# A change to a kernel

A Trainium2 kernel in raw Bass. Each change is traced through the code before it is run; then its result is given, and at the end why.

## The inputs

From the reference program:

~~~python
D_MODEL = 1024
BATCH = 1
SEQ = 256
DEPTH = 2
GRID_W = 64
CTX_LEN = 256
RMS_EPS = 1e-6
N_MOD = 9
FFN_HIDDEN = 2816
GM_GROUPS = 4
GM_WIDTH = 512
GM_CHUNK = 128
DN_HEADS = 4
DN_HEAD_DIM = 128
DN_WIDTH = DN_HEADS * DN_HEAD_DIM
DN_CONV = 5
DN_CHUNK = 64
MLA_HEADS = 8
MLA_NOPE = 64
MLA_ROPE = 32
MLA_QK = MLA_NOPE + MLA_ROPE
MLA_V = 64
MLA_WIDTH = MLA_HEADS * MLA_V
MLA_Q_LORA = 384
MLA_KV_LORA = 256
Q_BLOCK = 128
ROPE_BASE = 10000.0
N_BRANCH = 3
IN_SPLITS = (2 * GM_WIDTH, 3 * DN_WIDTH, DN_WIDTH, 4 * DN_HEADS, MLA_Q_LORA, MLA_KV_LORA + MLA_ROPE, N_BRANCH * D_MODEL)
IN_WIDTH = sum(IN_SPLITS)
kernel_name = 'hybrid_gmlp_deltanet_mla_prefix_dit'
_drawn_inputs = setup_inputs
def setup_inputs(seed: int = 0) -> dict:
    key = jax.random.key(seed)
    keys = iter(jax.random.split(key, 48))
    f32 = jnp.float32
    L, D = DEPTH, D_MODEL
    def nrm(shape, scale):
        return jax.random.normal(next(keys), shape, f32) * scale
    def gain(shape):
        return 1.0 + 0.05 * jax.random.normal(next(keys), shape, f32)
    dt = jnp.exp(jax.random.uniform(next(keys), (L, 2, DN_HEADS), f32, math.log(1e-3), math.log(1e-1)))
    a_log = jnp.log(jax.random.uniform(next(keys), (L, 2, DN_HEADS), f32, 1.0, 16.0))
    return {
        'x': nrm((BATCH, SEQ, D), 1.0),
        'c': nrm((BATCH, D), 1.0),
        'ctx': nrm((BATCH, CTX_LEN, D), 1.0),
        'c_ctx': nrm((D,), 1.0),
        'ada_w': nrm((L, D, N_MOD * D), D ** -0.5),
        'ada_b': nrm((L, N_MOD * D), 0.02),
        'ffn1_norm': gain((L, D)),
        'ffn1_w_gu': nrm((L, D, 2 * FFN_HIDDEN), D ** -0.5),
        'ffn1_w_down': nrm((L, FFN_HIDDEN, D), FFN_HIDDEN ** -0.5),
        'mix_norm': gain((L, D)),
        'w_in': nrm((L, D, IN_WIDTH), D ** -0.5),
        'gm_ln': gain((L, GM_WIDTH)),
        'gm_ws': nrm((L, GM_GROUPS, GM_CHUNK, GM_CHUNK), GM_CHUNK ** -0.5),
        'gm_bs': 1.0 + nrm((L, GM_GROUPS, GM_CHUNK), 0.1),
        'dn_conv': nrm((L, DN_CONV, 3 * DN_WIDTH), DN_CONV ** -0.5),
        'dn_a_log': a_log,
        'dn_dt_bias': jnp.log(jnp.expm1(dt)),
        'dn_out_norm': gain((L, DN_HEAD_DIM)),
        'mla_q_norm': gain((L, MLA_Q_LORA)),
        'mla_w_uq': nrm((L, MLA_Q_LORA, MLA_HEADS * MLA_QK), MLA_Q_LORA ** -0.5),
        'mla_kv_norm': gain((L, MLA_KV_LORA)),
        'mla_w_ukv': nrm((L, MLA_KV_LORA, MLA_HEADS * (MLA_NOPE + MLA_V)), MLA_KV_LORA ** -0.5),
        'mla_qk_norm_q': gain((L, MLA_QK)),
        'mla_qk_norm_k': gain((L, MLA_QK)),
        'w_branch_gm': nrm((L, GM_WIDTH, D), GM_WIDTH ** -0.5),
        'w_branch_dn': nrm((L, DN_WIDTH, D), DN_WIDTH ** -0.5),
        'w_branch_mla': nrm((L, MLA_WIDTH, D), MLA_WIDTH ** -0.5),
        'w_out': nrm((L, D, D), D ** -0.5),
        'ffn2_norm': gain((L, D)),
        'ffn2_w_gu': nrm((L, D, 2 * FFN_HIDDEN), D ** -0.5),
        'ffn2_w_down': nrm((L, FFN_HIDDEN, D), FFN_HIDDEN ** -0.5),
    }
def setup_inputs(seed=0):
    import zlib
    import numpy as np
    out = dict(_drawn_inputs(seed))
    spreads = {}
    factors = {'gm_ln': 3.185,
     'dn_out_norm': 3.54,
     'mla_q_norm': 8.0,
     'mla_kv_norm': 7.604,
     'mla_qk_norm_q': 8.0,
     'mla_qk_norm_k': 8.0}
    for name, (base, spread) in spreads.items():
        noise = np.random.default_rng([zlib.crc32(name.encode()), seed]).standard_normal(out[name].shape)
        drawn = base * np.exp(spread * noise) if base else spread * noise
        out[name] = jnp.asarray(drawn.astype(out[name].dtype))
    for name, factor in factors.items():
        out[name] = (out[name] * factor).astype(out[name].dtype)
    return out
~~~

## The kernel

This version passes the check below. Parts that the changes do not touch are left out, as marked.

~~~python
from contextlib import ExitStack
import numpy as np
import concourse.bass as bass
from concourse import mybir
F32 = mybir.dt.float32
F32R = mybir.dt.float32r
ACT = mybir.ActivationFunctionType
ALU = mybir.AluOpType
AX = mybir.AxisListType
P = 128
D = 1024
DC = D // P
SEQ = 256
CTX = 256
T = SEQ + CTX
DEPTH = 2
FFN = 2816
FC = FFN // P
EPS = 1e-6
GMW = 512
GMC = GMW // P
HEADS = 4
MH = 8
NOPE = 64
ROPE = 32
QK = NOPE + ROPE
LQ = 384
LKV = 256
GRID_W = 64
LEVELS = 7
UNIT = 256
PANEL = 8 * UNIT
RING = 3
HALF = PANEL // 2
HALVES = 3
ADA_PANELS = 36
ADA_FIRST = 8
ADA_PAIR = 2
PAR = {}
# ... lines 40 to 45 left out
NPAR = _at
CST = {}
# ... lines 48 to 52 left out
NCST = _at
def constants():
    c = np.zeros((P, NCST), np.float32)
    def put(name, a, rows=slice(0, P)):
        at, n = CST[name]
        c[rows, at:at + n] = a.reshape(a.shape[0], n)
# ... lines 59 to 93 left out
    def rows(w, cols):
        w = w[:, cols]
        return w.reshape(w.shape[0] // P, P, w.shape[1]).transpose(1, 0, 2)
    def half(a):
        if pending:
            out.append(np.concatenate([pending.pop(), a.reshape(P, -1)], axis=1))
        else:
            pending.append(a.reshape(P, -1))
    def put(*parts):
        assert not pending
        panel = np.zeros((P, PANEL), np.float32)
        at = 0
        for part in parts:
            flat = part.reshape(P, -1)
            panel[:, at:at + flat.shape[1]] = flat
            at += flat.shape[1]
        out.append(panel)
    def chunk(w, c0):
        a = rows(w, slice(c0, c0 + P))
        full = np.zeros((P, 8, P), np.float32)
        full[:, :a.shape[1], :a.shape[2]] = a
        half(full)
    def std(w, c0):
        chunk(w, c0)
        chunk(w, c0 + P)
    def ada_half(l, n):
        p, part = divmod(n, 2)
        half(rows(inp["ada_w"][l][part * 512:(part + 1) * 512], slice(p * UNIT, (p + 1) * UNIT)))
    def ada(l, p):
        ada_half(l, 2 * p)
        ada_half(l, 2 * p + 1)
# ... lines 125 to 194 left out
    def feat(v):
        return v.reshape(-1, P).T
    for l in range(DEPTH):
        def put(name, a, rows=slice(0, P)):
            at, n = PAR[name]
            out[rows, l, at:at + n] = a.reshape(a.shape[0], n)
# ... lines 201 to 212 left out
def modulation_params(inp):
    both = [np.concatenate([inp["ada_b"][l], inp["ffn1_norm"][l], inp["mix_norm"][l], inp["ffn2_norm"][l]])
            for l in range(DEPTH)]
    return np.stack(both).reshape(DEPTH, 96, P).transpose(2, 0, 1)
def panel_kinds():
    out, start = ["split"] * ADA_FIRST, {}
    def ffn(l, f, carry):
        start[l, "gu", f] = len(out)
        out.extend(["split"] * (FC // 2 * (2 + ADA_PAIR * carry)))
        start[l, "down", f] = len(out)
        out.extend(["split"] * (12 + 6 * carry))
# ... lines 224 to 237 left out
KINDS, START = panel_kinds()
N_PANELS = len(KINDS)
def product_owners():
    number, owner = {}, []
    def add(key, who):
        number[key] = len(owner)
        owner.append(who)
# ... lines 245 to 292 left out
def backbone(nc, wts, par_d, cst_d, mod_d, x_d, c_d, out_d, dbg=None):
    number, owner, counts = product_owners()
    split_before = np.cumsum([0] + [k != "raw" for k in KINDS]).tolist()
    with ExitStack() as ctx:
        def sb(name, shape, dt=F32):
            return ctx.enter_context(nc.sbuf_tensor(name, shape, dt))
        def sem(name):
            return ctx.enter_context(nc.semaphore(name))
# ... lines 301 to 317 left out
        SLOT = T * 4
        ARENA = 48 * SLOT
        base = -(-nc.sbuf_base // 32) * 32
        sb("arena", [P, 48 * T])
        def at(name, slot, n, dt=F32):
            return nc.alloc_sbuf_tensor_at(name, [P, n, T], dt, offset=base + slot * SLOT)
# ... lines 324 to 330 left out
        def view(at, n, w=T):
            return work[:, at * T:at * T + n * w].rearrange("p (n w) -> p n w", w=w)
# ... lines 333 to 348 left out
        S = view(16, 2)
        E = view(18, 2)
        EG = view(20, 2)
        att = view(22, 2)
        mt = view(24, 2)
        ml = view(26, 2)
        X = view(28, 2)
        XT = view(30, 2)
        Y = view(32, 2)
        gB = view(34, 2)
        vnew, nwT, kd, kg = mt, X, Y, gB
        vT = view(32, 2)
        acc = view(30, 2)
        CONV = 16 * T
# ... lines 363 to 385 left out
        bank = [ctx.enter_context(nc.psum_tensor(f"bank{i}", [P, 512], F32)) for i in range(8)]
        def C(name, rows=slice(0, P)):
            at, n = CST[name]
            return cst[rows, at:at + n]
        def par_of(name, a=0, b=None, rows=slice(0, P)):
            at, n = PAR[name]
            return par[rows, at + a:at + (n if b is None else b)]
        ident, ones = C("ident"), C("ones")
        tail = slice(NOPE, QK)
        def heads(ap):
            return ap.rearrange("p (h c) -> p h c", h=HEADS)
        cond_in = sem("cond_in")
        inputs_in = sem("inputs_in")
# ... lines 399 to 443 left out
        att_pt = sem("att_pt")
        att_o = sem("att_o")
        att_y = sem("att_y")
        conv_done = sem("conv_done")
        conv_silu = sem("conv_silu")
        tok_t = sem("tok_t")
        tok_c = sem("tok_c")
        dt_ready = sem("dt_ready")
        dt_ln = sem("dt_ln")
        g_ready = sem("g_ready")
        dpe = [sem(f"delta_product{d}") for d in range(2)]
        dact = [sem(f"delta_act{d}") for d in range(2)]
        ddve = [sem(f"delta_dve{d}") for d in range(2)]
        dpool = [sem(f"delta_pool{d}") for d in range(2)]
        decays_spread = [sem(f"decays_spread{d}") for d in range(2)]
        m_ready = sem("m_ready")
        yb_ready = sem("yb_ready")
        eps_ready = sem("eps_ready")
        act_step = sem("act_step")
        dve_step = sem("dve_step")
        pool_step = sem("pool_step")
        out_done = sem("out_done")
        ATT = [0, 4 * MH]
        S_BANKS = (0, 1, 4, 5)
        class Steps:
            def __init__(self, eng, s):
                self.eng, self.s, self.n = eng, s, 0
            def __call__(self, ins):
                ins.then_inc(self.s, 1)
                self.n += 1
                return self.n
            def wait(self, n=None):
                self.eng.wait_ge(self.s, self.n if n is None else n)
        def unit_plan():
            plan, n, m = {}, 0, 0
            def add(key, k):
                nonlocal n, m
                plan[key] = (n, m, k)
                n += 1
                m += k
# ... lines 484 to 498 left out
        def width(l):
            return T if l + 1 < DEPTH else SEQ
        def halves(nt):
            return [(0, slice(0, SEQ)), (1, slice(SEQ, T))][:nt // SEQ]
        def count_after(q, who):
            return counts[who][q + 1]
        def wait_drained(eng, key):
            q = number[key] if isinstance(key, tuple) else key
            eng.wait_ge(drained[owner[q]], count_after(q, owner[q]))
        def wait_product(eng, key):
            eng.wait_ge(prod, number[key] + 1)
        def bank_of(key):
            return bank[number[key] % 4]
        ORDER = [[2, 3, 0, 1], [3, 2, 1, 0]]
        D_PE, D_ACT, D_DVE, D_POOL = 18, 11, 16, 6
        block = ctx.enter_context(nc.Block())
        def half_source(slot, part):
            at = slot * PANEL + part * HALF
            return ring[:, at:at + HALF]
        class Splits:
            def __init__(self, one):
                self.one, self.n, self.r, self.per = one, 0, 0, 0
            def next(self, count=1):
                for _ in range(count):
                    while self.n < N_PANELS and KINDS[self.n] == "raw":
                        self.n += 1
                    if self.n >= N_PANELS:
                        return
                    self.one(self.n, split_before[self.n], self.r, self.per)
                    self.n += 1
            def past(self, start, half):
                self.upto(START[start] + half // 2 + 2)
            def upto(self, n):
                while self.n < min(n, N_PANELS):
                    if KINDS[self.n] == "raw":
                        self.n += 1
                    else:
                        self.next()
# ... lines 537 to 559 left out
            sp.wait_ge(out_done, 16 * DC)
        @block.gpsimd
        def _(pool):
            pool.memset(eps, EPS).then_inc(eps_ready, 1)
            pool.wait_ge(inputs_in, 16 * (DC + 2))
            for l in range(DEPTH):
                pool.wait_ge(att_y, ATT[l] + width(l) // P * MH)
                for a in (0, 258):
                    last = pool.memset(convin[:, :, :, a:a + 2], 0.0)
                last.then_inc(pads, 1)
                for j in range(4):
                    it = l * 4 + j
                    for n in range(1, LEVELS):
                        for d in range(2):
                            if n == 1:
                                pool.wait_ge(ddve[d], it * D_DVE + 4)
                            elif n == 2:
                                pool.wait_ge(ddve[d], it * D_DVE + 5)
                            else:
                                pool.wait_ge(dpe[d], it * D_PE + 2 + 2 * (n - 2))
                            dst = (ml if n % 2 == 0 else E)[:, d, :]
                            mask = C("level")[:, n * P:(n + 1) * P].unsqueeze(1).to_broadcast([P, HEADS, P])
                            pool.tensor_tensor(heads(dst), heads(mt[:, d, :]), mask, ALU.mult).then_inc(dpool[d], 1)
        @block.scalar
        def _(act):
            step = Steps(act, act_step)
            def round_panel(n, sb, r, per):
                for part in range(2):
                    b = 2 * sb + part
                    if part == 0:
                        act.wait_ge(panel_in[n % RING], 16 * (n // RING + 1) + r * (16 * per // RING))
                    if b >= HALVES:
                        act.wait_ge(half_used, b - HALVES + 1 + r * (2 * per))
                    act.activation(w_hi[:, b % HALVES, :], half_source(n % RING, part), ACT.Copy).then_inc(hi_ready, 1)
            splits = Splits(round_panel)
            def ada_copy(l, p, r=0, per=0):
                g = ADA_PANELS * l + p
                act.wait_ge(ada_product, g + 1 + r * per)
                if g:
                    act.wait_ge(ada_done, g + r * per)
                act.activation(ada_rows[:, :], bank[6][0:4, 0:UNIT], ACT.Copy).then_inc(ada_copied, 1)
            def square(key, k, src, rows=slice(0, P), w=T, buf=sq):
                n, m, _ = units[key]
                m += k
                if m >= 4:
                    act.wait_ge(summed, m - 3)
                act.activation(buf[rows, m % 4, 0:w], src, ACT.Square).then_inc(squares, 1)
            def root(key, size, w=T, rows=slice(0, P)):
                n, m, k = units[key]
                act.wait_ge(summed, m + k)
                if n >= 2:
                    act.wait_ge(scaled, n - 1)
                act.activation(rt[rows, n % 2, 0:w], bank[4 + n % 2][rows, 0:w], ACT.Sqrt, bias=eps[rows, :],
                               scale=1.0 / size).then_inc(roots, 1)
# ... lines 614 to 630 left out
            def ffn(l, f, w, carry):
# ... lines 632 to 636 left out
                def pair(i, loop=None):
                    r = 0 if loop is None else loop
                    more = r * body
                    def rounded(c):
                        act.wait_ge(drained["v"], v0 + 2 * i + c + 1 + 2 * more)
                        dst = flat[:, bass.ds(more * (2 * T) + (2 * i + c) * T, w)] if loop is not None else h_hi[:, 2 * i + c, 0:w]
                        act.activation(dst, sg[:, c, 0:w], ACT.Copy).then_inc(hidden_rounded, 1)
                    def gate(c):
                        act.wait_ge(prod, q0 + 1 + 4 * i + c + 4 * more)
                        if i:
                            act.wait_ge(hidden_ready, h0 + 2 * i + c - 1 + 2 * more)
                        act.activation(sg[:, c, 0:w], bank[(q0 + c) % 4][:, 0:w], ACT.Silu).then_inc(drained["a"], 1)
# ... lines 649 to 700 left out
            for l in range(DEPTH):
# ... lines 702 to 768 left out
                for i in range(nt * MH + 2):
                    if i < nt * MH:
# ... lines 771 to 774 left out
                        if a >= 4:
                            act.wait_ge(att_t, a - 3)
                        act.activation(pr[:, s, keys], bank[S_BANKS[s]][:, keys], ACT.Exp,
                                       scale=QK ** -0.5, bias=nb[:, s:s + 1],
                                       accum_out=rs[:, s:s + 1]).then_inc(att_exp, 1)
# ... lines 780 to 788 left out
                act.wait_ge(par_in, 16 * (l + 1))
                act.activation(t1, t1, ACT.Exp, scale=-1.0)
                act.activation(beta, gab[:, :, 8:16], ACT.Exp, scale=-1.0)
                step(act.activation(expa, par_of("a_log"), ACT.Exp))
                step.wait()
                act.activation(t1, t1, ACT.Ln, bias=ones[:, 0:1]).then_inc(dt_ln, 1)
                def conv_in(c):
                    key = (l, "qkv", c)
                    if c % 2 == 0:
                        splits.upto(START[l, "qkv"] + c // 2 + 2)
                    wait_product(act, key)
                    if 12 * l + c >= 3:
                        act.wait_ge(conv_done, 12 * l + c - 2)
                    act.activation(convin[:, c % 3, :, 2:258],
                                   bank_of(key)[:, :].rearrange("p (s w) -> p s w", s=2),
                                   ACT.Copy).then_inc(drained["a"], 1)
                def conv_out(c):
                    act.wait_ge(conv_done, 12 * l + c + 1)
                    dst = qT[:, c, :] if c < 4 else kT[:, c - 4, :] if c < 8 else vT[:, c % 2, :]
                    if c >= 10:
                        act.wait_ge(tok_t, 8 * l + c - 9)
                    act.activation(dst, acc[:, c % 2, :], ACT.Silu).then_inc(conv_silu, 1)
                def tok_copy(i):
                    act.wait_ge(tok_t, 8 * l + i + 1)
                    dst = (vtok if i < 4 else ktok)[:, :, (i % 4) * P:(i % 4 + 1) * P]
                    act.activation(dst, bank[6][:, :].rearrange("p (t c) -> p t c", t=4),
                                   ACT.Copy).then_inc(tok_c, 1)
                conv_in(0)
# ... lines 817 to 828 left out
                    if i > 0:
                        root((l, "qk", i - 1), 1.0)
                    if 2 <= i <= 5:
                        tok_copy(2 + i)
                    if i >= 5:
                        c = i - 5
                        if c == 1:
                            splits.upto(START[l, "z"] + 2)
                        elif c == 3:
                            splits.upto(START[l, "z"] + 3)
                        wait_product(act, (l, "z", c))
                        act.activation(sq[:, c, 0:w], bank_of((l, "z", c))[:, 0:w], ACT.Silu).then_inc(drained["a"], 1)
                for j in range(4):
                    it = l * 4 + j
                    for d in range(2):
                        A = bank[3 * d]
                        act.wait_ge(ddve[d], it * D_DVE + 1)
                        act.activation(E[:, d, :], E[:, d, :], ACT.Exp).then_inc(dact[d], 1)
                        act.activation(EG[:, d, :], A[:, :], ACT.Exp).then_inc(dact[d], 1)
                        act.wait_ge(ddve[d], it * D_DVE + 2)
                        act.activation(egam[:, d, :], gamc[:, d, :], ACT.Exp)
                        act.activation(kds[:, d, :], kds[:, d, :], ACT.Exp).then_inc(dact[d], 1)
                    for n in range(LEVELS):
                        for d in range(2):
                            act.wait_ge(dpe[d], it * D_PE + (3 if n == 0 else 2 + 2 * n))
                            act.activation((X if n == 0 else Y)[:, d, :], bank[3 * d][:, :],
                                           ACT.Copy).then_inc(dact[d], 1)
                    for d in range(2):
                        act.wait_ge(dpe[d], it * D_PE + 16)
                        act.activation(nwT[:, d, :], bank[3 * d][:, :], ACT.Copy, scale=-1.0).then_inc(dact[d], 1)
                for d in range(2):
                    act.wait_ge(ddve[d], (l * 4 + 4) * D_DVE)
                for i in range(4):
                    square((l, "o", i), 0, yb[:, i, 0:w], w=w, buf=o_sq)
                for i in range(4):
# ... lines 864 to 890 left out
        def _(pe):
            class Weights:
                def __init__(self):
                    self.n, self.part, self.r, self.per = 0, 0, 0, 0
                    self.release, self.left, self.following = None, None, None
                    self.unreported, self.owed, self.count = 0, 0, 0
                def raw(self):
                    n = self.n
                    assert KINDS[n] == "raw"
                    pe.wait_ge(panel_in[n % RING], 16 * (n // RING + 1))
                    self.n += 1
                    self.left, self.release = self.release, None
                    self.following = n % RING
                    self.owed = 0
                    return ring[:, n % RING * PANEL:(n % RING + 1) * PANEL]
# ... lines 906 to 922 left out
                def both(self):
                    assert self.part == 0
                    first = self.half()
                    left, owed = self.left, self.owed
                    second = self.half()
                    self.left, self.owed, self.unreported = left, owed, 2
                    return first, second
                def used(self, ins):
                    self.count += 1
                    if self.left is not None:
                        ins.then_inc(panel_left[self.left], 1)
                        self.left = None
                    elif self.owed and self.count > 1:
                        ins.then_inc(half_used, 1)
                        self.owed -= 1
                    if self.following is not None:
                        self.release, self.following = self.following, None
                    return ins
            weights = Weights()
            def free_bank(key):
                q = number[key]
                if q >= 4:
                    wait_drained(pe, q - 4)
            def product(out, parts, signal):
                for n, (lhsT, rhs) in enumerate(parts):
                    last = weights.used(pe.matmul(out, lhsT, rhs, start=n == 0, stop=n == len(parts) - 1))
                if signal is not None:
                    last.then_inc(signal, 1)
            def split_matmul(out, lhs, rhs, start, stop):
                for n, (a, b) in enumerate(((0, 0), (1, 0), (0, 1))):
                    last = weights.used(pe.matmul(out, lhs[a], rhs[b], start=start and n == 0, stop=stop and n == 2))
                return last
            def ada_turn(l, p, r=0, per=0):
                pe.wait_ge(ada_copied, ADA_PANELS * l + p + 1 + r * per)
                for c in range(2):
                    at = 2 * (2 * p + c)
                    out = bank[7][:, at:at + 2] if isinstance(r, int) else bank[7][:, bass.ds(r * (4 * per) + at, 2)]
                    last = pe.matmul(out, ada_rows[:, c * P:(c + 1) * P], C("fold", slice(0, 4)), start=True,
                                     stop=True)
                last.then_inc(ada_done, 1)
# ... lines 963 to 976 left out
            def sums(key, w=T, buf=sq):
                n, m, count = units[key]
                if n >= 2:
                    pe.wait_ge(roots, n - 1)
                for k in range(count):
                    pe.wait_ge(squares, m + k + 1)
                    pe.matmul(bank[4 + n % 2][:, 0:w], ones, buf[:, (m + k) % 4, 0:w],
                              start=k == 0, stop=k == count - 1).then_inc(summed, 1)
            def std(keys, w, src, ready, base):
                for c, key in enumerate(keys):
                    w2 = weights.half()
                    free_bank(key)
                    for k in range(DC):
                        if ready is not None:
                            pe.wait_ge(ready, base + k + 1)
                        last = split_matmul(bank_of(key)[:, 0:w], [x[:, k, :] for x in w2],
                                            [x[:, k, 0:w] for x in src], k == 0, k == DC - 1)
                    ready = None
                    last.then_inc(prod, 1)
            def head_sum(key, hd, w=T):
                n, m, count = units[key]
                if hd == 0:
                    pe.wait_ge(roots, n - 1)
                pe.wait_ge(squares, m + hd + 1)
                pe.matmul(bank[4 + n % 2][0:32, 0:w], C("pick", slice(0, QK))[:, 31 - hd:63 - hd],
                          sq[0:QK, (m + hd) % 4, 0:w], start=hd == 0, stop=hd == count - 1).then_inc(summed, 1)
            def streamed(outs, w, src, ready, base):
                for c, w2 in enumerate(weights.both()):
                    outs[c] = (outs[c], w2)
                for k in range(DC):
                    pe.wait_ge(ready, base + k + 1)
                    for out, w2 in outs:
                        last = split_matmul(out, [x[:, k, :] for x in w2], [x[:, k, 0:w] for x in src], k == 0,
                                            k == DC - 1)
                        if k == DC - 1:
                            last.then_inc(prod, 1)
# ... lines 1013 to 1096 left out
            for l in range(DEPTH):
# ... lines 1098 to 1157 left out
                def rotate_q(hd):
                    wait_drained(pe, (l, "q_spread", hd))
                    if hd or l:
                        pe.wait_ge(q_ready, MH * l + hd)
                    pe.matmul(bank[6][tail, 0:SEQ], C("rot", tail), qq[tail, hd, 0:SEQ], start=True,
                              stop=True).then_inc(q_rot, 1)
                pe.wait_ge(krw_ready, l + 1)
                pe.wait_ge(scaled, units[(l, "cq")][0] + 1)
                def spread(kind, w):
                    n = units[(l, kind)][0]
                    pe.wait_ge(inverted, 2 * l + 1 + (kind == "q"))
                    for hd in range(MH):
                        key = (l, kind + "_spread", hd)
                        free_bank(key)
                        pe.matmul(bank_of(key)[:, 0:w], ident[0:MH, hd:hd + 1].to_broadcast([MH, P]),
                                  rt[0:MH, n % 2, 0:w], start=True, stop=True).then_inc(prod, 1)
                        if kind == "q" and hd:
                            rotate_q(hd - 1)
# ... lines 1176 to 1189 left out
                for i in range(na + 3):
# ... lines 1191 to 1198 left out
                    if 1 < i <= na + 1:
# ... lines 1200 to 1204 left out
                        for n in range(nk):
                            last = pe.transpose(bank[2 + a % 2][:, n * P:(n + 1) * P], pr[:, a % 4, n * P:(n + 1) * P],
                                                ident)
                        last.then_inc(att_t, 1)
                    if i > 2:
# ... lines 1210 to 1222 left out
                def turn(i, src):
                    if 8 * l + i:
                        pe.wait_ge(tok_c, 8 * l + i)
                    for t in range(4):
                        last = pe.transpose(bank[6][:, t * P:(t + 1) * P], src[:, t * P:(t + 1) * P], ident)
                    last.then_inc(tok_t, 1)
                for p in range(6):
# ... lines 1230 to 1244 left out
                for j in range(4):
                    it = l * 4 + j
                    tiles = [ORDER[d][j] for d in range(2)]
                    def each(what, d):
                        for hd in range(HEADS):
                            last = what(hd, slice(hd * P, (hd + 1) * P), slice(tiles[d] * P, (tiles[d] + 1) * P))
                        last.then_inc(dpe[d], 1)
                    def mm(out, lhsT, rhs, start=True, stop=True):
                        return pe.matmul(out, lhsT, rhs, start=start, stop=stop)
                    for d in range(2):
                        pe.wait_ge(decays_spread[d], it + 1)
                        if it:
                            pe.wait_ge(ddve[d], it * D_DVE - 1)
                        mm(bank[6][:, 4 * d:4 * d + 4], C("upto" if d == 0 else "from"),
                           g[:, tiles[d], 4 * d:4 * d + 4])
                    for d in range(2):
                        A, upto = bank[3 * d], C("upto" if d == 0 else "from")
                        each(lambda hd, c, t: mm(A[:, c], gB[:, d, c], upto), d)
                    for d in range(2):
                        B, K = bank[3 * d + 1], bank[3 * d + 2]
                        if it:
                            pe.wait_ge(ddve[d], it * D_DVE)
                        def pairs(hd, c, t):
                            mm(B[:, c], kT[:, hd, t], kT[:, hd, t])
                            return mm(K[:, c], kT[:, hd, t], qT[:, hd, t])
                        each(pairs, d)
                    for d in range(2):
                        pe.wait_ge(ddve[d], it * D_DVE + 5)
                        pe.wait_ge(dact[d], it * D_ACT + 2)
                        each(lambda hd, c, t: pe.transpose(bank[3 * d][:, c], XT[:, d, c], ident), d)
                    for n in range(1, LEVELS):
                        level = E if n % 2 else ml
                        for d in range(2):
                            pe.wait_ge(dpool[d], it * D_POOL + n)
                            if n == 1:
                                pe.wait_ge(dact[d], it * D_ACT + 4)
                            else:
                                pe.wait_ge(ddve[d], it * D_DVE + 6 + n)
                            each(lambda hd, c, t: mm(bank[3 * d][:, c], level[:, d, c], X[:, d, c]), d)
                        for d in range(2):
                            pe.wait_ge(dact[d], it * D_ACT + 4 + n)
                            def step_z(hd, c, t):
                                if n < LEVELS - 1:
                                    mm(bank[3 * d + 1][:, c], XT[:, d, c], Y[:, d, c])
                                return mm(bank[3 * d + 2][:, c], Y[:, d, c], XT[:, d, c])
                            each(step_z, d)
                    for d in range(2):
                        pe.wait_ge(ddve[d], it * D_DVE + 13)
                        each(lambda hd, c, t: mm(bank[3 * d][:, c], kg[:, d, c], XT[:, d, c]), d)
                    for d in range(2):
                        pe.wait_ge(dact[d], it * D_ACT + 11)
                        def fresh(hd, c, t):
                            last = mm(bank[3 * d + 1][:, c], XT[:, d, c], vtok[:, tiles[d], c], stop=j == 0)
                            if j:
                                last = mm(bank[3 * d + 1][:, c], nwT[:, d, c], S[:, d, c], start=False)
                            return last
                        each(fresh, d)
                    for d in range(2):
                        pe.wait_ge(ddve[d], it * D_DVE + 14)
                        def outs(hd, c, t):
                            last = None
                            if tiles[d] < nt:
                                if j:
                                    mm(bank[3 * d][:, c], S[:, d, c], EG[:, d, c], stop=False)
                                last = mm(bank[3 * d][:, c], vnew[:, d, c], att[:, d, c], start=j == 0)
                            if j < 3:
                                last = mm(bank[3 * d + 2][:, c], kd[:, d, c], vnew[:, d, c])
                            return last
                        each(outs, d)
                for d in range(2):
                    pe.wait_ge(ddve[d], (l * 4 + 4) * D_DVE)
                for c in range(2):
                    sums((l, "o", c), w, o_sq)
# ... lines 1318 to 1350 left out
        def _(dve):
            step = Steps(dve, dve_step)
            tt, ts, stt = dve.tensor_tensor, dve.tensor_scalar, dve.scalar_tensor_tensor
            def rest_of_panel(n, sb, r, per):
                for part in range(2):
                    b = 2 * sb + part
                    dve.wait_ge(hi_ready, b + 1 + r * (2 * per))
                    tt(w_lo[:, b % HALVES, :], half_source(n % RING, part),
                       w_hi[:, b % HALVES, :].bitcast(F32), ALU.subtract).then_inc(
                           panel_left[n % RING] if part else lo_first, 1)
            splits = Splits(rest_of_panel)
            def reciprocal_root(key, w=T, rows=slice(0, P)):
                n = units[key][0]
                r = rt[rows, n % 2, 0:w]
                dve.wait_ge(roots, n + 1)
                step(dve.reciprocal(r, r))
                step.wait()
                return r
# ... lines 1369 to 1382 left out
            def norm(l, i, w):
                n = units[(l, "norm", i)][0]
                r = reciprocal_root((l, "norm", i), w)
                def rest(k):
                    dve.wait_ge(u_rounded, (3 * l + i) * DC + k + 1)
                    for s, cols in halves(w):
                        last = stt(u_lo[:, k, cols], sq[:, k % 4, cols], mods[:, l, 3 * i * DC + k, s:s + 1],
                                   u_hi[:, k, cols].bitcast(F32), ALU.add, ALU.subtract)
                    last.then_inc(mod_done, 1)
                for k in range(DC + 1):
# ... lines 1393 to 1405 left out
            def modulations(l, part):
                a, b = ((0, 2 * DC), (2 * DC, 3 * DC), (3 * DC, 9 * DC))[part]
                dve.wait_ge(ada_done, ADA_PANELS * l + (ADA_FIRST, ADA_PANELS - 7, ADA_PANELS)[part])
                step(tt(mods[:, l, a:b, :], bank[7][:, 2 * a:2 * b].rearrange("p (c s) -> p c s", s=2),
                        mod_par[:, l, a:b].unsqueeze(2).to_broadcast([P, b - a, 2]), ALU.add))
                step.wait()
                for i in ((0,), (), (1, 2))[part]:
                    c = (3 * i + 1) * DC
                    step(stt(scales[:, l, i, :, :], mods[:, l, c:c + DC, :], 1.0,
                             mod_par[:, l, 72 + i * DC:72 + (i + 1) * DC].unsqueeze(2).to_broadcast([P, DC, 2]),
                             ALU.add, ALU.mult))
                if part:
# ... lines 1418 to 1421 left out
            def residual(key, l, i, j, w, norm_key):
                wait_product(dve, key)
                for s, cols in halves(w):
                    last = stt(h[:, j, cols], bank_of(key)[:, cols], mods[:, l, (3 * i + 2) * DC + j, s:s + 1],
                               h[:, j, cols], ALU.mult, ALU.add)
                last.then_inc(drained["v"], 1)
                if norm_key is not None and j < DC - 1:
                    wait_drained(dve, key)
                    square_sum(norm_key, j, units_width[norm_key])
            def ffn(l, f, w, carry):
# ... lines 1432 to 1437 left out
                def pair(i, loop=None):
                    r = 0 if loop is None else loop
                    more = r * body
                    def up(c):
                        dve.wait_ge(prod, q0 + 4 * i + 3 + c + 4 * more)
                        dve.wait_ge(drained["a"], a0 + 2 * i + c + 1 + 2 * more)
                        tt(sg[:, c, 0:w], sg[:, c, 0:w], bank[(q0 + 2 + c) % 4][:, 0:w],
                           ALU.mult).then_inc(drained["v"], 1)
                    def rest(c):
                        if loop is not None:
                            at = more * (2 * T) + (2 * i + c) * T
                            hi, lo = flat_hi[:, bass.ds(at, w)], flat_lo[:, bass.ds(at, w)]
                        else:
                            hi, lo = h_hi[:, 2 * i + c, 0:w], h_lo[:, 2 * i + c, 0:w]
                        dve.wait_ge(hidden_rounded, h0 + 2 * i + c + 1 + 2 * more)
                        tt(lo, sg[:, c, 0:w], hi.bitcast(F32), ALU.subtract).then_inc(hidden_ready, 1)
                    splits.next(2)
                    if carry is not None and i:
# ... lines 1456 to 1484 left out
                for j in range(DC):
# ... lines 1486 to 1488 left out
                    residual((l, "down", f, j), l, 0 if f == 0 else 2, j, w, following)
            def rope(dst, source, at, out_sem):
                tmp = rsin[tail, at, 0:SEQ]
                step(tt(tmp, source, C("sin", tail), ALU.mult))
                step(tt(dst, dst, C("cos", tail), ALU.mult))
                step.wait()
                return tt(dst, dst, tmp, ALU.add).then_inc(out_sem, 1)
            dve.wait_ge(cond_ready, 1)
            tt(c4[:, :, 2:4], cond[:, :, :], c4[:, :, 0:2].bitcast(F32), ALU.subtract).then_inc(c_ready, 1)
            for p in range(ADA_FIRST):
                splits.upto(p + 2)
# ... lines 1500 to 1504 left out
            for l in range(DEPTH):
# ... lines 1506 to 1538 left out
                dve.wait_ge(ab_read, l + 1)
                step(tt(gab[:, :, 0:8], gab[:, :, 0:8], par_of("dt_bias").unsqueeze(1).to_broadcast([P, 4, 8]), ALU.add))
                step.wait()
                step(ts(t1, gab[:, :, 0:8], -1.0, None, ALU.mult))
# ... lines 1543 to 1553 left out
                for c in range(GMC):
                    key = (l, "spatial", c)
                    wait_product(dve, key)
                    bias = par_of("gm_bs", c * P, (c + 1) * P).unsqueeze(1).to_broadcast([P, nt, P])
                    stt(gtmp[:, c % 2, 0:w].rearrange("p (t c) -> p t c", c=P),
                        bank_of(key)[:, 0:w].rearrange("p (t c) -> p t c", c=P),
# ... lines 1560 to 1617 left out
                step.wait()
                step(stt(g, g, -1.0, expa.unsqueeze(1).to_broadcast([P, 4, 8]), ALU.mult, ALU.mult))
                step(dve.reciprocal(beta, beta))
                step.wait()
# ... lines 1622 to 1652 left out
                def per_head(x):
                    return x.unsqueeze(2).to_broadcast([P, HEADS, P])
                for j in range(4):
                    it = l * 4 + j
                    tiles = [ORDER[d][j] for d in range(2)]
                    def spread_decays(j):
                        for d in range(2):
                            dve.tensor_copy(heads(gB[:, d, :]),
                                            per_head(g[:, ORDER[d][j], 4 * d:4 * d + 4])).then_inc(decays_spread[d], 1)
                    if j == 0:
                        spread_decays(0)
                    for d in range(2):
                        A = heads(bank[3 * d][:, :])
                        end = P - 1 if d == 0 else 0
                        dve.wait_ge(dpe[d], it * D_PE + 1)
                        step(dve.tensor_copy(gamc[:, d, :], bank[6][:, 4 * d:4 * d + 4]))
                        step.wait()
                        step(tt(heads(E[:, d, :]), A, per_head(gamc[:, d, :]), ALU.subtract))
                        step(tt(kds[:, d, :], A[:, :, end], gamc[:, d, :], ALU.subtract))
                        step.wait()
                        stt(heads(E[:, d, :]), heads(E[:, d, :]), 0.0,
                            C("not_upto" if d == 0 else "not_from").unsqueeze(1).to_broadcast([P, HEADS, P]),
                            ALU.min, ALU.add).then_inc(ddve[d], 1)
                        dve.wait_ge(ddve[d], it * D_DVE + 1)
                        dve.sem_inc(ddve[d], 1)
                    for d in range(2):
                        dve.wait_ge(dpe[d], it * D_PE + 2)
                        dve.wait_ge(dact[d], it * D_ACT + 1)
                        tt(att[:, d, :], bank[3 * d + 2][:, :], E[:, d, :], ALU.mult).then_inc(ddve[d], 1)
                        step(tt(mt[:, d, :], bank[3 * d + 1][:, :], E[:, d, :], ALU.mult))
                        step.wait()
                        tt(heads(mt[:, d, :]), heads(mt[:, d, :]), per_head(beta[:, tiles[d], 4 * d:4 * d + 4]),
                           ALU.mult).then_inc(ddve[d], 1)
                    for d in range(2):
                        dve.wait_ge(ddve[d], it * D_DVE + 4)
                        step(tt(heads(ml[:, d, :]), heads(mt[:, d, :]),
                                C("level")[:, 0:P].unsqueeze(1).to_broadcast([P, HEADS, P]), ALU.mult))
                        step.wait()
                        tt(heads(XT[:, d, :]), ident.unsqueeze(1).to_broadcast([P, HEADS, P]), heads(ml[:, d, :]),
                           ALU.subtract).then_inc(ddve[d], 1)
                    for d in range(2):
                        end = P - 1 if d == 0 else 0
                        qs = qT[:, :, tiles[d] * P:(tiles[d] + 1) * P]
                        dve.wait_ge(dact[d], it * D_ACT + 3)
                        step(dve.tensor_copy(eL[:, d, :], heads(EG[:, d, :])[:, :, end]))
                        step.wait()
                        tt(heads(EG[:, d, :]), heads(EG[:, d, :]), qs, ALU.mult).then_inc(ddve[d], 1)
                        tt(heads(kg[:, d, :]), heads(ktok[:, tiles[d], :]), per_head(egam[:, d, :]),
                           ALU.mult).then_inc(ddve[d], 1)
                    for n in range(1, LEVELS):
                        for d in range(2):
                            dve.wait_ge(dpe[d], it * D_PE + 3 + 2 * n)
                            if n < LEVELS - 1:
                                step(tt(X[:, d, :], X[:, d, :], bank[3 * d + 1][:, :], ALU.subtract))
                            tt(XT[:, d, :], XT[:, d, :], bank[3 * d + 2][:, :], ALU.subtract).then_inc(ddve[d], 1)
                    for d in range(2):
                        step(tt(heads(kd[:, d, :]), heads(ktok[:, tiles[d], :]), per_head(kds[:, d, :]), ALU.mult))
                        dve.wait_ge(dpe[d], it * D_PE + 17)
                        tt(heads(vnew[:, d, :]), heads(bank[3 * d + 1][:, :]),
                           per_head(beta[:, tiles[d], 4 * d:4 * d + 4]), ALU.mult).then_inc(ddve[d], 1)
                    if j < 3:
                        spread_decays(j + 1)
                    for d in range(2):
                        dve.wait_ge(dpe[d], it * D_PE + 18)
                        t = tiles[d]
                        if t < nt:
                            out = yb[:, :, t * P:(t + 1) * P]
                            o = heads(bank[3 * d][:, :])
                            if j % 2 == 0:
                                dve.tensor_copy(out, o).then_inc(ddve[d], 1)
# ... lines 1723 to 1726 left out
                    for d in range(2):
                        if j == 3:
                            dve.wait_ge(ddve[d], (it + 1) * D_DVE - 1)
                            dve.sem_inc(ddve[d], 1)
                        elif j:
                            step(tt(heads(S[:, d, :]), heads(S[:, d, :]), per_head(eL[:, d, :]), ALU.mult))
                            step.wait()
                            tt(S[:, d, :], S[:, d, :], bank[3 * d + 2][:, :], ALU.add).then_inc(ddve[d], 1)
                        else:
                            dve.tensor_copy(S[:, d, :], bank[3 * d + 2][:, :]).then_inc(ddve[d], 1)
                    for d in range(2):
                        dve.wait_ge(ddve[d], (it + 1) * D_DVE)
                for i in range(4):
                    if i == 2:
# ... lines 1741 to 1747 left out
                for pair in range(DC // 2):
                    more = l + 1 < DEPTH
                    splits.upto(START[l, "merge", pair] + (5 if more else 3))
                    for b in range(3):
                        for c in range(2):
# ... lines 1753 to 1755 left out
                            m = macc[:, c, 0:w]
                            dst = m if b == 0 else mtmp[:, c, 0:w]
                            tt(dst, sig[:, 2 * b + c, 0:w], bank_of(key)[:, 0:w], ALU.mult).then_inc(drained["v"], 1)
                            if b:
                                wait_drained(dve, key)
# ... lines 1761 to 1768 left out
                    for c in range(2):
                        j = 2 * pair + c
                        dve.wait_ge(m_rounded, DC * l + j + 1)
                        tt(m_lo[:, j, 0:w], macc[:, c, 0:w], m_hi[:, j, 0:w].bitcast(F32),
                           ALU.subtract).then_inc(m_ready, 1)
                if l + 1 < DEPTH:
                    modulations(l + 1, 0)
# ... lines 1776 to 1783 left out
_NAMES = ("wts", "par", "cst", "mod", "x", "c")
def kernel(**inputs):
# ... lines 1786 to 1797 left out
    args = [nc.dram_tensor("in_" + n, arrays[n].shape, F32, kind="ExternalInput").ap() for n in _NAMES]
    args.append(nc.dram_tensor("out", (D, SEQ), F32, kind="ExternalOutput").ap())
# ... lines 1800 to 1803 left out
~~~

## The check

Each version is built for the chip and then run in the instruction-level simulator with its race detector on. The run must end, and the outputs must be finite and agree with the reference within bounds. A version can fail by a data race, a semaphore race, a deadlock, NaN or inf, wrong values, a read of memory that it has not written, or a refusal by the build. The simulator fills memory that was never written with NaN and refuses most reads of bytes that still belong to an earlier tile.

## Change 1, to the kernel above

~~~diff
--- before.py
+++ after.py
@@ -456,6 +456,7 @@
         ddve = [sem(f"delta_dve{d}") for d in range(2)]
         dpool = [sem(f"delta_pool{d}") for d in range(2)]
         decays_spread = [sem(f"decays_spread{d}") for d in range(2)]
+        x_updated = [sem(f"x_updated{d}") for d in range(2)]
         m_ready = sem("m_ready")
         yb_ready = sem("yb_ready")
         eps_ready = sem("eps_ready")
@@ -572,12 +573,12 @@
                     for n in range(1, LEVELS):
                         for d in range(2):
                             if n == 1:
-                                pool.wait_ge(ddve[d], it * D_DVE + 4)
+                                pool.wait_ge(ddve[d], it * D_DVE + 3)
                             elif n == 2:
                                 pool.wait_ge(ddve[d], it * D_DVE + 5)
                             else:
                                 pool.wait_ge(dpe[d], it * D_PE + 2 + 2 * (n - 2))
-                            dst = (ml if n % 2 == 0 else E)[:, d, :]
+                            dst = (ml if n % 2 else E)[:, d, :]
                             mask = C("level")[:, n * P:(n + 1) * P].unsqueeze(1).to_broadcast([P, HEADS, P])
                             pool.tensor_tensor(heads(dst), heads(mt[:, d, :]), mask, ALU.mult).then_inc(dpool[d], 1)
         @block.scalar
@@ -841,11 +842,10 @@
                 for j in range(4):
                     it = l * 4 + j
                     for d in range(2):
-                        A = bank[3 * d]
-                        act.wait_ge(ddve[d], it * D_DVE + 1)
+                        act.wait_ge(ddve[d], it * D_DVE + 2)
                         act.activation(E[:, d, :], E[:, d, :], ACT.Exp).then_inc(dact[d], 1)
-                        act.activation(EG[:, d, :], A[:, :], ACT.Exp).then_inc(dact[d], 1)
-                        act.wait_ge(ddve[d], it * D_DVE + 2)
+                        act.activation(EG[:, d, :], bank[3 * d][:, :], ACT.Exp).then_inc(dact[d], 1)
+                    for d in range(2):
                         act.activation(egam[:, d, :], gamc[:, d, :], ACT.Exp)
                         act.activation(kds[:, d, :], kds[:, d, :], ACT.Exp).then_inc(dact[d], 1)
                     for n in range(LEVELS):
@@ -1269,20 +1269,21 @@
                             return mm(K[:, c], kT[:, hd, t], qT[:, hd, t])
                         each(pairs, d)
                     for d in range(2):
-                        pe.wait_ge(ddve[d], it * D_DVE + 5)
+                        pe.wait_ge(ddve[d], it * D_DVE + 4)
                         pe.wait_ge(dact[d], it * D_ACT + 2)
                         each(lambda hd, c, t: pe.transpose(bank[3 * d][:, c], XT[:, d, c], ident), d)
                     for n in range(1, LEVELS):
-                        level = E if n % 2 else ml
+                        level = ml if n % 2 else E
                         for d in range(2):
                             pe.wait_ge(dpool[d], it * D_POOL + n)
                             if n == 1:
                                 pe.wait_ge(dact[d], it * D_ACT + 4)
                             else:
-                                pe.wait_ge(ddve[d], it * D_DVE + 6 + n)
+                                pe.wait_ge(x_updated[d], it * (LEVELS - 2) + n - 1)
                             each(lambda hd, c, t: mm(bank[3 * d][:, c], level[:, d, c], X[:, d, c]), d)
                         for d in range(2):
                             pe.wait_ge(dact[d], it * D_ACT + 4 + n)
+                            pe.wait_ge(ddve[d], it * D_DVE + (5 if n == 1 else 6 + n))
                             def step_z(hd, c, t):
                                 if n < LEVELS - 1:
                                     mm(bank[3 * d + 1][:, c], XT[:, d, c], Y[:, d, c])
@@ -1678,18 +1679,18 @@
                     for d in range(2):
                         dve.wait_ge(dpe[d], it * D_PE + 2)
                         dve.wait_ge(dact[d], it * D_ACT + 1)
-                        tt(att[:, d, :], bank[3 * d + 2][:, :], E[:, d, :], ALU.mult).then_inc(ddve[d], 1)
                         step(tt(mt[:, d, :], bank[3 * d + 1][:, :], E[:, d, :], ALU.mult))
                         step.wait()
                         tt(heads(mt[:, d, :]), heads(mt[:, d, :]), per_head(beta[:, tiles[d], 4 * d:4 * d + 4]),
                            ALU.mult).then_inc(ddve[d], 1)
-                    for d in range(2):
-                        dve.wait_ge(ddve[d], it * D_DVE + 4)
-                        step(tt(heads(ml[:, d, :]), heads(mt[:, d, :]),
+                        dve.wait_ge(ddve[d], it * D_DVE + 3)
+                        step(tt(heads(XT[:, d, :]), heads(mt[:, d, :]),
                                 C("level")[:, 0:P].unsqueeze(1).to_broadcast([P, HEADS, P]), ALU.mult))
                         step.wait()
-                        tt(heads(XT[:, d, :]), ident.unsqueeze(1).to_broadcast([P, HEADS, P]), heads(ml[:, d, :]),
+                        tt(heads(XT[:, d, :]), ident.unsqueeze(1).to_broadcast([P, HEADS, P]), heads(XT[:, d, :]),
                            ALU.subtract).then_inc(ddve[d], 1)
+                    for d in range(2):
+                        tt(att[:, d, :], bank[3 * d + 2][:, :], E[:, d, :], ALU.mult).then_inc(ddve[d], 1)
                     for d in range(2):
                         end = P - 1 if d == 0 else 0
                         qs = qT[:, :, tiles[d] * P:(tiles[d] + 1) * P]
@@ -1703,7 +1704,7 @@
                         for d in range(2):
                             dve.wait_ge(dpe[d], it * D_PE + 3 + 2 * n)
                             if n < LEVELS - 1:
-                                step(tt(X[:, d, :], X[:, d, :], bank[3 * d + 1][:, :], ALU.subtract))
+                                tt(X[:, d, :], X[:, d, :], bank[3 * d + 1][:, :], ALU.subtract).then_inc(x_updated[d], 1)
                             tt(XT[:, d, :], XT[:, d, :], bank[3 * d + 2][:, :], ALU.subtract).then_inc(ddve[d], 1)
                     for d in range(2):
                         step(tt(heads(kd[:, d, :]), heads(ktok[:, tiles[d], :]), per_head(kds[:, d, :]), ALU.mult))
~~~

### Trace

1. The hunks in order.
 - A new list `x_updated[d]` of two semaphores.
 - Pool: level 1 waits `ddve` +3 instead of +4, and the buffer parity flips, so odd levels go to `ml` and even levels to `E`.
 - ACT: one wait of `ddve` +2 replaces the waits of +1 and +2. `egam` and `kds` move into a second loop over d.
 - PE: the transpose waits `ddve` +4 instead of +5, and `level` parity flips. The level product for n ≥ 2 waits `x_updated` instead of `ddve` +6+n. `step_z` gains a `ddve` wait.
 - DVE: `mt` and `XT` come before `att`, `XT` serves as its own temporary in place of `ml`, and its wait is `ddve` +3.
 - DVE: the X update increments `x_updated` instead of `dve_step`.

2. Renumbered `ddve[d]` within one `it` (D_DVE = 16):
 - E is 1 and the bare `sem_inc` is 2.
 - `mt` is 3 (was 4), `XT` is 4 (was 5), `att` is 5 (was 3).
 - `EG` is 6 and `kg` is 7.
 - XT updates n=1..6 are 8..13. `vnew` is 14, the output is 15, `S` is 16.

 The total still fills 16, so later iterations keep their base. Every increment comes from DVE. The bare `dve.sem_inc(ddve[d], 1)` sits behind `dve.wait_ge(ddve[d], it * D_DVE + 1)`, so a value names one event.

3. `dpe[d]`: A is 1, pairs 2, transpose 3, level product n is 2+2n, `step_z` n is 3+2n (n=6: 14 and 15), `kg` product 16, `fresh` 17, `outs` 18. `dact[d]` after the change: E exp 1, EG exp 2, kds exp 3, X copy 4, Y copies 5..10, `nwT` 11. These are the old numbers. Two loops over d do not alter the per-d order.

4. ACT hunk. Does EG exp read bank 3d while DVE reads it? DVE's two subtractions from A finish at `step.wait()` before the stt that gives `ddve` 1, and ACT waits +2. `egam` reads `gamc`, and `kds` was written by the same waited steps. Both come after the +2 wait for that d in the first loop. DVE's `dact` +3 wait covers EG, `egam` and `kds`: the Trainium skill's PSUM page states that ScalarE's queue is strict FIFO, and the increment fires on completion of `kds`. Ordered.

5. Does waiting for both d's before `kds` block anything? DVE issues increments 1 and 2 for d=0 and d=1 in its first loop. That loop waits `dpe` +1, which precedes the pairs on PE and needs nothing from this iteration's ACT. DVE then waits `dact` +1. There is no cycle.

6. Pool level 1 at it=0: waits `ddve` 3, meaning the finished second `mt` write with `beta`. It writes `ml`. Earlier readers of `ml` are the level products 1, 3, 5 of the preceding iteration (dpe 4, 8, 12). DVE had passed `dpe` 18 of that iteration before this `mt`, so they are done. At j=0 the slots 26–27 may hold another phase's data. DVE reached `ddve` 3 only behind `dpe` +2 and `dact` +1, hence after the earlier PE and ACT work in program order, and DVE's own earlier operations precede the increment.

7. Pool level 2 writes `E` and waits `ddve` 5, which is `att`. `E` is read by the first `mt` product, then by `att`. Both are finished at 5, and ACT's exp of E is behind `dact` +1. Level 3 writes `ml` after dpe 4 (product 1, reader of `ml`). Level 4 writes `E` after dpe 6 (product 2). Level 6 writes `E` after dpe 10 (product 4). PE's `level = ml if n % 2 else E` agrees with each. The next `it` writes E on DVE after `dpe` 18, past product 6 at 14. The parity is consistent.

8. DVE's new block for d=0: `mt` is written with a step, waited for, then multiplied by `beta` (+3). `dve.wait_ge(ddve[d], it * D_DVE + 3)` makes the read of `mt` safe, which matters because the Trainium skill's VectorE page says the pipeline drain does not make a same-engine read-after-write safe. `XT = mt*mask` is followed by `step.wait()`, then `ident - XT` in place. The in-place output and input are the identical range in a `tensor_tensor`, which has no 2-port mode, so no half is overwritten early.

9. Is `XT` still in use when it becomes a temporary? Its last readers are product 16 and `fresh` 17 of the preceding iteration, and DVE waited for 17 and 18. At j=0 it aliases `acc`, read by ACT in `conv_out`. Those activations precede the E exp on ACT, and DVE waits `dact` +1. Safe.

10. PE transpose: `ddve` 4 is the finished `XT`, and `dact` 2 is the EG exp that reads bank 3d. `att` may run at the same time, but it reads bank 2 or 5 while the transpose writes 0 or 3. Level product 1 also writes bank 3d, after `dact` 4 has emptied it. No bank is shared.

11. `step_z` n=1 writes bank 3d+1 (read by `mt`, 3) and bank 3d+2 (read by `att`, 5). It now waits `ddve` 5, exactly covering the moved `att`. For n=2 the wait is 8, XT update 1, which read bank 3d+2. For n=6 the wait is 12, XT update 5. The X update stands before it on DVE and is also covered by `x_updated`.

12. `x_updated`: X is updated for n=1..5, five per `it`, which equals LEVELS-2. Product n waits `it*5 + n-1`: at it=0, n=2 waits 1 and n=6 waits 5. At it=3, n=4 waits 18, the third update of that iteration. At it=7, n=6 waits 40, the last. Only DVE increments it, so each value is exact.

13. Does product n lose anything by not waiting for XT update n-1? It reads `level` (dpool) and `X`, and writes bank 3d, whose reader, Y copy n-1, was waited for by `step_z` n-1. XT is not touched. The Y copy n overwrites Y after dpe 2+2n, later than `step_z` n-1 since PE matmuls complete in order. The `XT` reads in `step_z` are guarded by 6+n. Nothing is lost.

14. DVE read-after-write on X: update n waits dpe 3+2n, and PE reached that only after `x_updated` n-1. XT update n likewise follows `step_z` n, which waited for the preceding XT write. For `nwT`, which overwrites X, dpe 16 follows product 6, which waited for update 5.

15. Is any later `step.wait` broken by the missing step increments? `Steps` counts its own calls, so the count shrinks with the increments. `kd` (Y) is written after the dpe 15 wait, past the last Y read. `fresh` writes bank 3d+1 after `dact` 11, itself after `ddve` 13. Two more semaphores are added. The full count is partly left out, but the printed lists are below the 256 on the core, of which some are reserved.

16. Values: the same mask for level 0, the same products and signs, only reordered. Pool operands are SBUF on all partitions, and no PSUM reaches Pool. No fault was found. The riskiest new access is `step_z` n=1 overwriting bank 3d+2 after `att` was moved late, closed by `pe.wait_ge(ddve[d], it * D_DVE + (5 if n == 1 else 6 + n))`. The forecast is a pass.

Verdict before the run: it passes the check (chance of passing: 93 in 100).

### Result

The version passed the check.

## Why change 1 passed

A near version failed with a data race:

~~~text
PsumBankConflict: PSUM bank conflict (core 0): PE WRITE(bank2) and the earlier DVE READ(bank2) both use PSUM bank 2, partitions 0-31, and nothing orders them: the earlier instruction is DVE instruction #678 and engine PE is only synchronized with DVE instructions through #677.
Prior Instruction I-16900 : DVE TensorTensor out=[dt.float32@work_52_set+11264:[[18432, 128], [1, 512]]] in=[dt.float32@bank2_set:[[512, 128], [1, 512]], dt.float32@work_52_set+9216:[[18432, 128], [1, 512]]] op=AluOpType.mult  update:S[delta_dve0]++1
[cut]
~~~

From that version to this one:

~~~diff
--- before.py
+++ after.py
@@ -457,4 +457,5 @@
         dpool = [sem(f"delta_pool{d}") for d in range(2)]
         decays_spread = [sem(f"decays_spread{d}") for d in range(2)]
+        x_updated = [sem(f"x_updated{d}") for d in range(2)]
         m_ready = sem("m_ready")
         yb_ready = sem("yb_ready")
@@ -1279,8 +1280,9 @@
                                 pe.wait_ge(dact[d], it * D_ACT + 4)
                             else:
-                                pe.wait_ge(ddve[d], it * D_DVE + 6 + n)
+                                pe.wait_ge(x_updated[d], it * (LEVELS - 2) + n - 1)
                             each(lambda hd, c, t: mm(bank[3 * d][:, c], level[:, d, c], X[:, d, c]), d)
                         for d in range(2):
                             pe.wait_ge(dact[d], it * D_ACT + 4 + n)
+                            pe.wait_ge(ddve[d], it * D_DVE + (5 if n == 1 else 6 + n))
                             def step_z(hd, c, t):
                                 if n < LEVELS - 1:
@@ -1703,5 +1705,5 @@
                             dve.wait_ge(dpe[d], it * D_PE + 3 + 2 * n)
                             if n < LEVELS - 1:
-                                step(tt(X[:, d, :], X[:, d, :], bank[3 * d + 1][:, :], ALU.subtract))
+                                tt(X[:, d, :], X[:, d, :], bank[3 * d + 1][:, :], ALU.subtract).then_inc(x_updated[d], 1)
                             tt(XT[:, d, :], XT[:, d, :], bank[3 * d + 2][:, :], ALU.subtract).then_inc(ddve[d], 1)
                     for d in range(2):
~~~

The change moves `att` last among its neighbours on DVE: it now increments `ddve[d]` to 5, after `mt` (3) and `XT` (4). PE's transpose waits only for 4, and level product 1 adds only `dpool` 1 and `dact` 4. None of these covers the read of `bank[3 * d + 2]` by `att`. `step_z` at n=1 writes that same bank: `mm(bank[3 * d + 2][:, c], Y[:, d, c], XT[:, d, c])`.

The line that keeps it right is `pe.wait_ge(ddve[d], it * D_DVE + (5 if n == 1 else 6 + n))`. The near version lacks it. Its message names PE WRITE(bank2) against DVE instruction #678, a multiply that reads bank2 and updates delta_dve0, with PE synchronized only through #677. That fits `att` for d=0, one DVE instruction past what PE had waited for; the message as shown does not print the PE instruction, but by the code the first PE write to that bank after `pairs` is `step_z` at n=1.

The rule, from the message: two engines may not use one PSUM bank on the same partitions unordered. The Trainium skill's PSUM page agrees: the chip raises an error for such pairs instead of arbitrating.

For n ≥ 2 the same line restores the order on `XT` and bank 3d+2 that the level product gave up when it moved to `x_updated`.

The trace in hindsight. The forecast was right. Step 11 decided it: `ddve` 5 for n=1, then 8 to 12 for n=2 to 6, recount correctly, as do the `x_updated` targets 1, 5, 18 and 40 in step 12. The result settles the bank-2 overwrite on the checker. Step 10 says only that the transpose avoids `att`'s bank; the near version's message shows the danger comes later, where step 11 places it. Step 7 closes an equal risk on `E`, with Pool level 2 waiting for `att`. Steps 6 and 9 lean on earlier phases partly left out, and step 15 on a semaphore count not fully printed; the pass answers the former for the simulator only.

To carry over. When a read of a PSUM bank is moved later on its engine and other waits are lowered to match, find the next write to that bank by another engine and check that a wait ahead of it on that engine covers the moved read.
